# A change to a kernel

A Trainium2 kernel in Tile. Each change is traced through the code before it is run; then its result is given, and at the end why.

## The inputs

From the reference program:

~~~python
D_MODEL = 1024
BATCH = 1
SEQ = 1024
DEPTH = 1
DEC_BATCH = 8
DEC_SEQ = 16
PAST_LEN = 1024
CHUNK = 64
HEAD_DIM = 64
N_HEADS = D_MODEL // HEAD_DIM
N_HEADS_SB = N_HEADS // 2
N_HEADS_CB = N_HEADS - N_HEADS_SB
W_SB = N_HEADS_SB * HEAD_DIM
W_CB = N_HEADS_CB * HEAD_DIM
MIX_WIDTH = W_SB + W_CB
BAND_CHUNKS = 8
BAND = BAND_CHUNKS * CHUNK
REL_MAX = 128
D_FF = -(-8 * D_MODEL // (3 * 256)) * 256
PLE_DIM = 256
QBLOCK = 128
EPS = 1e-6
kernel_name = "hymba_stickbreak_chunkband_stream_step"
_drawn_inputs = setup_inputs
def setup_inputs(seed: int = 0) -> dict:
    key = jax.random.key(seed)
    ks = jax.random.split(key, 24)
    n = jax.random.normal
    f = jnp.float32
    lb = min(BAND, PAST_LEN)
    return {
        "x_prompt": n(ks[0], (BATCH, SEQ, D_MODEL), f),
        "x_sample": n(ks[1], (DEC_BATCH, DEC_SEQ, D_MODEL), f),
        "p_prompt": n(ks[2], (DEPTH, BATCH, SEQ, PLE_DIM), f),
        "p_sample": n(ks[3], (DEPTH, DEC_BATCH, DEC_SEQ, PLE_DIM), f),
        "cache_sb_k": n(ks[4], (DEPTH, DEC_BATCH, PAST_LEN, N_HEADS_SB, HEAD_DIM), f),
        "cache_sb_v": n(ks[5], (DEPTH, DEC_BATCH, PAST_LEN, N_HEADS_SB, HEAD_DIM), f),
        "cache_cb_k": n(ks[6], (DEPTH, DEC_BATCH, lb, N_HEADS_CB, HEAD_DIM), f),
        "cache_cb_v": n(ks[7], (DEPTH, DEC_BATCH, lb, N_HEADS_CB, HEAD_DIM), f),
        "g_mix": 1.0 + 0.05 * n(ks[8], (DEPTH, D_MODEL), f),
        "w_in": n(ks[9], (DEPTH, D_MODEL, 3 * MIX_WIDTH), f) * D_MODEL ** -0.5,
        "rel_table": 0.5 * n(ks[10], (DEPTH, 2 * REL_MAX + 1, N_HEADS_CB), f),
        "g_out_sb": 1.0 + 0.05 * n(ks[11], (DEPTH, W_SB), f),
        "g_out_cb": 1.0 + 0.05 * n(ks[12], (DEPTH, W_CB), f),
        "w_out": n(ks[13], (DEPTH, MIX_WIDTH, D_MODEL), f) * MIX_WIDTH ** -0.5,
        "g_ffn": 1.0 + 0.05 * n(ks[14], (DEPTH, D_MODEL), f),
        "w_gate": n(ks[15], (DEPTH, D_MODEL, D_FF), f) * D_MODEL ** -0.5,
        "w_up": n(ks[16], (DEPTH, D_MODEL, D_FF), f) * D_MODEL ** -0.5,
        "w_down": n(ks[17], (DEPTH, D_FF, D_MODEL), f) * D_FF ** -0.5,
        "g_ple": 1.0 + 0.05 * n(ks[18], (DEPTH, D_MODEL), f),
        "w_ple_gate": n(ks[19], (DEPTH, D_MODEL, D_MODEL), f) * D_MODEL ** -0.5,
        "w_ple_proj": n(ks[20], (DEPTH, PLE_DIM, D_MODEL), f) * PLE_DIM ** -0.5,
        "g_final": 1.0 + 0.05 * n(ks[21], (D_MODEL,), f),
    }
def setup_inputs(seed=0):
    import zlib
    import numpy as np
    out = dict(_drawn_inputs(seed))
    spreads = {}
    factors = {'g_ple': 21.545}
    for name, (base, spread) in spreads.items():
        noise = np.random.default_rng([zlib.crc32(name.encode()), seed]).standard_normal(out[name].shape)
        drawn = base * np.exp(spread * noise) if base else spread * noise
        out[name] = __import__('jax').numpy.asarray(drawn.astype(out[name].dtype))
    for name, factor in factors.items():
        out[name] = (out[name] * factor).astype(out[name].dtype)
    return out
~~~

## The kernel

This version passes the check below. Parts that the changes do not touch are left out, as marked.

~~~python
from contextlib import ExitStack
from itertools import zip_longest
import numpy as np
import concourse.bacc as _bacc
import concourse.bass as bass
import concourse.tile as tile
from concourse import mybir
from concourse._compat import with_exitstack
from concourse.bass_utils import run_bass_kernel_spmd as _run
from concourse.masks import make_identity
F32 = mybir.dt.float32
F32R = mybir.dt.float32r
BF16 = mybir.dt.bfloat16
AF = mybir.ActivationFunctionType
ALU = mybir.AluOpType
AX = mybir.AxisListType
PSUM = bass.MemoryType.PSUM
DRAM = bass.MemoryType.DRAM
P = 128
D = 1024
KT = 8
NP = 8
NT = 9
HD = 64
DFF = 2816
EPS = 1e-6
NEG = -1e30
LATE = 3
OB, TB = 1, 1
def interleave(main, side, ratio):
    due = 0.0
    for _ in main:
        due += ratio
        while due >= 1.0:
            due -= 1.0
            if next(side, "end") == "end":
                due = float("-inf")
    for _ in side:
        pass
@with_exitstack
def tile_hymba_step(
# ... lines 42 to 52 left out
    w_in: bass.AP,
    rel: bass.AP,
    rel_new: bass.AP,
    g_out_sb: bass.AP,
# ... lines 57 to 77 left out
):
    nc = tc.nc
    V, A, G, T = nc.vector, nc.scalar, nc.gpsimd, nc.tensor
    cst = ctx.enter_context(tc.tile_pool(name="cst", bufs=1))
    dram = ctx.enter_context(tc.tile_pool(name="dram", bufs=1, space=DRAM))
    ident = cst.tile([P, P], F32, name="ident")
    make_identity(nc, ident)
    identb = cst.tile([P, P], BF16, name="identb")
    V.tensor_copy(identb, ident)
    maskb = cst.tile([P, P], BF16, name="maskb")
    G.memset(maskb, 0.0)
    G.affine_select(out=maskb, in_=maskb, pattern=[[-1, P]], compare_op=ALU.is_ge, fill=NEG, base=-1,
                    channel_multiplier=1)
    nhalf = cst.tile([P, 16], F32, name="nhalf")
    V.memset(nhalf, -0.5)
    g_out = cst.tile([P, KT], F32, name="g_out")
    zero = cst.tile([P, P], F32, name="zero")
# ... lines 95 to 100 left out
    def mm3(out, ah, al, bh, bl, start, stop):
        T.matmul(out, lhsT=ah, rhs=bh, start=start, stop=False)
        T.matmul(out, lhsT=ah, rhs=bl, start=False, stop=False)
        T.matmul(out, lhsT=al, rhs=bh, start=False, stop=stop)
    def sub(eng, out, a, hi):
        eng.tensor_tensor(out, a, hi.bitcast(F32), op=ALU.subtract)
    def rstd_of(pool, ss, n, scale, tag):
        r = pool.tile([P, n], F32, name="r_" + tag, tag="r_" + tag)
        V.tensor_scalar(r[:, :n], ss, scale, EPS, op0=ALU.mult, op1=ALU.add)
        G.tensor_tensor(r[:, :n], r[:, :n], nhalf[:, :n], op=ALU.pow)
        return r
    def load_row(pool, src, tag):
        t_ = pool.tile([P, D], F32, name="row_" + tag, tag=tag)
        nc.sync.dma_start(t_, src.broadcast_to([P, D]))
        return t_
    class Chunks:
        def __init__(self, pool, pre, width, raws, pairs):
            self.pool, self.pre, self.width, self.raws, self.pairs = pool, pre, width, raws, pairs
        def raw(self, src, k, n):
            r = self.pool.tile([P, self.width], F32, name=self.pre + "raw", tag=self.pre + "raw", bufs=self.raws)
            v = r[:, : k * n].rearrange("p (k n) -> p k n", k=k)
            nc.sync.dma_start(v, src)
            return v
        def pair(self, k, n):
            out = []
            for part in ("hi", "lo"):
                t_ = self.pool.tile([P, self.width], F32R, name=self.pre + part, tag=self.pre + part, bufs=self.pairs)
                out.append(t_[:, : k * n].rearrange("p (k n) -> p k n", k=k))
            return out
        def parts(self, v, k, n, cuts, eng=None):
            h, l = self.pair(k, n)
            s = k // cuts
            for i in range(cuts):
                o = slice(i * s, (i + 1) * s)
                A.copy(h[:, o], v[:, o])
                sub(eng or G, l[:, o], v[:, o], h[:, o])
            return h, l
        def load(self, src, k, n, cuts=2):
            return self.parts(self.raw(src, k, n), k, n, cuts)
    def cols(w, c, n=256):
        return w[:, c * n : (c + 1) * n].rearrange("(k p) c -> p k c", p=P)
    class Transposed:
        def __init__(self):
            self.t = [[[None, None] for g in range(3)] for n in "hl"]
        def add(self, pool, half, name):
            for n in range(2):
                for g in range(3):
                    self.t[n][g][half] = pool.tile([P, KT // 2, 384], F32R, name=f"{name}{'hl'[n]}{g}{half}")
        def rows(self, g, k):
            return [self.t[n][g][k // 4][:, k % 4] for n in range(2)]
        def tok(self, t, k):
            g, o = divmod(t, 3)
            return [v[:, o * P : (o + 1) * P] for v in self.rows(g, k)]
        def dst(self, t, half):
            g, o = divmod(t, 3)
            return [self.t[n][g][half][:, :, o * P : (o + 1) * P] for n in range(2)]
    def transposed(pst, h, hT, t):
        for half in range(2):
            dh, dl = hT.dst(t, half)
            pt = pst.tile([P, 512], F32, name="pt", tag="T")
            for j in range(4):
                c = (half * 4 + j) * P
                T.transpose(pt[:, j * P : (j + 1) * P], h[:, c : c + P], ident)
            pv = pt.rearrange("p (k n) -> p k n", k=4)
            A.copy(dh, pv)
            sub(V, dl, pv, dh)
    def normed(pool, x, g_row, t, bufs=2):
        h = pool.tile([P, D], F32, name="hrow", tag="hrow", bufs=bufs)
        ss = pool.tile([P, 1], F32, name="ss", tag="ss")
        A.activation(h, x, AF.Square, accum_out=ss)
        r = rstd_of(pool, ss, 1, 1.0 / D, "n")
        V.scalar_tensor_tensor(h, x, r[:, 0:1], g_row, op0=ALU.mult, op1=ALU.mult)
        return h
    qkT = [[[dram.tile([4, P, NT * P], F32, name=f"{nm}T{g}{n}") for n in "hl"] for nm in "qk"] for g in range(2)]
    vhl = [dram.tile([2, NT * P, 512], F32, name=f"v{g}") for g in range(2)]
    mixp = [dram.tile([NP * P, P], F32, name=f"mixp{i}") for i in range(8)]
    proj = dram.tile([NT * P, D], F32, name="proj")
    mixs = [dram.tile([8 * P, HD], F32, name=f"mixs{i}") for i in range(2)]
    kv_prompt = {(0, 1): sb_k_p, (0, 2): sb_v_p, (1, 1): cb_k_p, (1, 2): cb_v_p}
    kv_sample = {(0, 1): sb_k_s, (0, 2): sb_v_s, (1, 1): cb_k_s, (1, 2): cb_v_s}
    def qkv_group(grp, ch, hT, stg, pso, pst):
        def parts(n, src, scale=1.0):
            hl = [stg.tile([P, 384], F32R, name=f"st{x}", tag=f"st{x}")[:, :n] for x in "hl"]
            if scale == 1.0:
                A.copy(hl[0], src)
                sub(V, hl[1], src, hl[0])
            else:
                A.activation(hl[0], src, AF.Copy, scale=scale)
                V.scalar_tensor_tensor(hl[1], src, scale, hl[0].bitcast(F32), op0=ALU.mult, op1=ALU.subtract)
            return [x.bitcast(F32) for x in hl]
        def transposed_out(w, c, g, hl):
            for x in range(2):
                nc.sync.dma_start(qkT[grp][w][x][c, :, g * 384 : (g + 1) * 384], hl[x])
        order = [(w, c) for w in (1, 2, 0) for c in range(2)]
        for i, (w, c) in enumerate(order):
                if i == 0:
                    nxt = ch.load(cols(w_in[0], (grp * 3 + w) * 2 + c), KT, 256, 4)
                wh, wl = nxt
                if i + 1 < len(order):
                    w2, c2 = order[i + 1]
                    nxt = ch.load(cols(w_in[0], (grp * 3 + w2) * 2 + c2), KT, 256, 2)
                if w == 0:
                    for pr in range(2):
                        m = slice(pr * P, (pr + 1) * P)
                        for g in range(3):
                            ps = pso.tile([P, 384], F32, name="ps", tag="O")
                            for k in range(KT):
                                mm3(ps, wh[:, k, m], wl[:, k, m], *hT.rows(g, k), k == 0, k == KT - 1)
                            transposed_out(0, c * 2 + pr, g, parts(384, ps, HD**-0.5))
                            yield
                    continue
                for g in range(3):
                    st = stg.tile([P, 3, 256], F32, name="st", tag="st", bufs=2)
                    for o in range(3):
                        ps = pso.tile([P, 256], F32, name="ps", tag="O")
                        for k in range(KT):
                            mm3(ps, *hT.tok(g * 3 + o, k), wh[:, k], wl[:, k], k == 0, k == KT - 1)
                        (V.tensor_copy if o % 2 else A.copy)(st[:, o], ps)
                        if o < 2:
                            yield
                    if w == 1:
                        for pr in range(2):
                            pt = pst.tile([P, 384], F32, name="pt", tag="T")
                            for o in range(3):
                                T.transpose(pt[:, o * P : (o + 1) * P], st[:, o, pr * P : (pr + 1) * P], ident)
                            transposed_out(1, c * 2 + pr, g, parts(384, pt))
                    else:
                        sv = stg.tile([P, 12, 2, HD], F32R, name="sv", tag="sv", bufs=1)
# ... lines 229 to 250 left out
    def decode(ch, dk):
        sel = dk.tile([P, 2, P], F32, name="sel")
        nc.sync.dma_start(sel, consts[:, 0:256].rearrange("p (a b) -> p a b", a=2))
        causal = dk.tile([P, 16], F32, name="causal")
        nc.sync.dma_start(causal, consts[:, 256:272])
        bias = dk.tile([P, 528], F32, name="bias")
        nc.sync.dma_start(bias, rel_new)
        new = {}
        def sample(grp, what):
            if what == "v":
                t_ = dk.tile([P, 2, 4, 2, HD], F32R, name="sv")
                nc.sync.dma_start(t_.bitcast(F32).rearrange("p c h x d -> p c (h x d)"),
                                  vhl[grp][:, NP * P :, :].rearrange("c p n -> p c n"))
                new[grp, what] = [t_[:, :, :, x, :] for x in range(2)]
                return
            for x in range(2):
                t_ = dk.tile([P, 4, P], F32R, name=f"s{what}{x}", tag=f"s{what}{x}")
                nc.sync.dma_start(t_.bitcast(F32), qkT[grp]["qk".index(what)][x][:, :, NP * P :].rearrange("c p n -> p c n"))
                new.setdefault((grp, what), []).append(t_)
# ... lines 270 to 272 left out
        for i in range(2):
            pair = [dk.tile([P, 4, P], F32R, name=f"qbd{i}{j}") for j in range(2)]
# ... lines 275 to 286 left out
        raws, split = {}, {}
        def fetch(i):
            kind, n, c = seq[i]
            grp, b = batch[n]["grp"], batch[n]["b"]
            src = ((cache_sb_k, cache_cb_k) if kind == "k" else (cache_sb_v, cache_cb_v))[grp]
            src = src[0, b, c * 256 : (c + 1) * 256]
            raws[i] = ch.raw(src.rearrange("(n p) h d -> p n (h d)", p=P), 2, 512)
        def prepare(i):
# ... lines 295 to 303 left out
            if c == 0:
# ... lines 305 to 316 left out
                st["w"] = dk.tile([P, nkc[grp] * 256 + 16], F32, name="wdec", tag="w", bufs=2)
# ... lines 318 to 320 left out
            for m in range(2):
                pt = ps["d"].tile([P, 512], F32, name="pt", tag="T")
# ... lines 323 to 335 left out
        def flip(srcs):
            pt = ps["d"].tile([P, 512], F32, name="pt", tag="T")
            for i, src in enumerate(srcs):
                T.transpose(pt[:, i * P : (i + 1) * P], src, ident)
            wt = dk.tile([P, 3, 2, P], F32R, name="wt", tag="wt", bufs=2)[:, : len(srcs)]
            wv = wt.rearrange("p n q (h x i) -> p (n q h) x i", h=4, x=2)
            pv = pt[:, : len(srcs) * P].rearrange("p (m i) -> p m i", i=16)
            A.copy(wv[:, :, 0, :], pv)
            sub(V, wv[:, :, 1, :], pv, wv[:, :, 0, :])
            return wt
        def scores(st, c, kh, kl):
            grp = st["grp"]
            nk = 272 if c == nkc[grp] - 1 else 256
            q, w = st["q"], st["w"][:, c * 256 : c * 256 + nk]
            sc = ps["s"].tile([P, 512], F32, name="sdec", tag="S")[:, :nk]
            for pr in range(4):
                mm3(sc, q[0][:, pr], q[1][:, pr], kh[:, pr], kl[:, pr], pr == 0, pr == 3)
            if grp == 0:
                A.activation(w, sc, AF.Sigmoid)
            else:
                mx = dk.tile([P, 1], F32, name="mx", tag="mx", bufs=4)
                V.tensor_tensor_reduce(w, sc, bias[:, c * 256 : c * 256 + nk], 1.0,
                                       -3e38 if st["mx"] is None else st["mx"], ALU.add, ALU.max, accum_out=mx)
                st["mx"] = mx
        def weights(st):
            n_old = nkc[st["grp"]] * 256
            n_all = n_old + 16
            if st["grp"] == 0:
                w = st["w"]
                G.tensor_tensor(w[:, n_old:], w[:, n_old:], causal, op=ALU.mult)
                keep = dk.tile([P, n_all], F32, name="keep", tag="keep", bufs=1)
                G.tensor_scalar(keep, w, -1.0, 1.0, op0=ALU.mult, op1=ALU.add)
                rev = keep[:, ::-1]
                V.tensor_tensor_scan(rev, rev, zero[:, 0:1].to_broadcast([P, n_all]), 1.0, op0=ALU.mult, op1=ALU.add)
                V.tensor_tensor(w[:, : n_all - 1], w[:, : n_all - 1], keep[:, 1:], op=ALU.mult)
                st["rs"] = None
            else:
                w, mx = st["w"], st["mx"]
                sm = dk.tile([P, 1], F32, name="sm", tag="sm", bufs=2)
                rs = dk.tile([P, 1], F32, name="rs", tag="rs", bufs=2)
                V.tensor_scalar(mx, mx, -1.0, None, op0=ALU.mult)
                A.activation(w, w, AF.Exp, bias=mx, accum_out=sm)
                V.reciprocal(rs, sm)
                st["rs"] = rs
            wn = dk.tile([P, P], F32, name="wn", tag="wn", bufs=2)
# ... lines 381 to 384 left out
        def outputs(st, c, vh, vl, wt):
            if c == 0:
                st["acc"] = ps["a"].tile([P, 2, 256], F32, name="acc", tag="A")
            acc, last = st["acc"], nkc[st["grp"]] - 1
            def add(wt_, vh_, vl_, first, last):
                for q in range(2):
                    s = wt_[:, q]
                    T.matmul(acc[:, q], lhsT=s, rhs=vh_[:, q], start=(first and q == 0), stop=False)
                    T.matmul(acc[:, q], lhsT=s, rhs=vl_[:, q], start=False, stop=(last and q == 1))
            if c == 0:
                add(wt[:, 0], *new[st["grp"], "v"], True, False)
                if st["grp"] == 0 and st["b"] == 7:
                    sample(1, "v")
            for n in range(2):
                add(wt[:, n + (c == 0)], *[v[:, n].rearrange("p (q c) -> p q c", q=2) for v in (vh, vl)], False, c == last and n == 1)
        def finish(st):
            b, acc = st["b"], st["acc"]
            own = dk.tile([P, 2, 64], F32, name="own", tag="own", bufs=2)
            av = acc.rearrange("p q (h d) -> p q h d", h=4)
            for h in range(4):
                s = slice(h * 32, h * 32 + 32)
                (V.tensor_copy if h % 2 else A.copy)(own[s], av[s, :, h, :])
            po = ps["d"].tile([P, 64], F32, name="po", tag="T")
            for q in range(2):
                T.matmul(po, lhsT=sel[:, q], rhs=own[:, q], start=(q == 0), stop=(q == 1))
            ss = dk.tile([P, 1], F32, name="ssd", tag="ssd", bufs=2)
            on = dk.tile([P, 64], F32, name="on", tag="on", bufs=2)
            ow = dk.tile([P, 64], F32, name="ow", tag="ow", bufs=2)
            if st["rs"] is not None:
                V.tensor_scalar(on, po, st["rs"], None, op0=ALU.mult)
            else:
                V.tensor_copy(on, po)
            A.activation(ow, on, AF.Square, accum_out=ss)
            r = rstd_of(dk, ss, 1, 1.0 / HD, "d")
            V.tensor_scalar(ow, on, r[:, 0:1], None, op0=ALU.mult)
            nc.sync.dma_start(mixs[st["grp"]][b * P : (b + 1) * P, :], ow)
        fetch(0)
        fetch(1)
        prepare(0)
        for i, (kind, n, c) in enumerate(seq):
            if i + 2 < len(seq):
                fetch(i + 2)
            late = i + 1 < len(seq) and seq[i + 1][2] == 0 and kind == "k"
            if i + 1 < len(seq) and not late:
                prepare(i + 1)
            h, l, wt = split.pop(i)
            if kind == "k":
                scores(batch[n], c, h, l)
                if c == nkc[batch[n]["grp"]] - 1:
                    weights(batch[n])
            else:
                outputs(batch[n], c, h, l, wt)
                if c == nkc[batch[n]["grp"]] - 1:
                    finish(batch[n])
# ... lines 439 to 441 left out
    def attention(ap_, ps, lag):
        def prepare(p8):
            grp, pr = divmod(p8, 4)
            st = {"pr": pr, "grp": grp}
            if grp:
                st["rs"] = ap_.tile([P, NP, 2], F32, name="rsum", tag="rsum", bufs=2)
            return st
        def head(st, hh):
            grp, pr = st["grp"], st["pr"]
            hs = slice(hh * 64, hh * 64 + 64)
            (qh, ql), (kh, kl) = [[qkT[grp][w][x][pr] for x in range(2)] for w in range(2)]
            hd = {}
            for nm, parts in (("qq", (ql, qh) if hh else (qh, ql)), ("kkh", (kh, kh))):
                t_ = ap_.tile([P, D], F32R, name=nm, tag=nm, bufs=2)
                for i in range(2):
                    nc.sync.dma_start(t_[i * 64 : i * 64 + 64].bitcast(F32), parts[i][hs, :D])
                hd[nm] = t_
            if hh == 0:
                st["kl"] = ap_.tile([P, D], F32R, name="kl", tag="kl", bufs=2)
                nc.sync.dma_start(st["kl"].bitcast(F32), kl[:, :D])
            hd["kl"], hd["qh"] = st["kl"][hs], hd["qq"][hs]
            vv = ap_.tile([P, NP, 2, HD], F32R, name="vv", tag="vv", bufs=2)
            hc = ((pr % 2) * 2 + hh) * P
            nc.sync.dma_start(
                vv.bitcast(F32).rearrange("p t x d -> p t (x d)"),
                vhl[grp][pr // 2, : NP * P, hc : hc + P].rearrange("(t p) n -> p t n", p=P),
            )
            hd["v"] = vv
            if st["grp"]:
                toep = ap_.tile([P, D], F32, name="toep", tag="keepa", bufs=3)[:, :640]
                nc.sync.dma_start(toep, rel[st["pr"] * 2 + hh])
                G.memset(toep[0:64, 576:640], NEG)
                G.memset(toep[64:128, 0:64], NEG)
                hd["toep"] = toep
            st[hh] = hd
        def scores(st, hh, t):
            grp, hd = st["grp"], st[hh]
            kb0 = max(0, t - 4) if grp else 0
            n = (t + 1 - kb0) * P
            w = ap_.tile([P, D], F32, name="w", tag="wa", bufs=lag + 1)[:, :n]
            cut = {5: 384, 6: 512, 7: 512, 8: 512}.get(n // P, n)
            qs = slice(t * P, (t + 1) * P)
            mx = None
            for lo, hi in ((0, cut), (cut, n)):
                if lo == hi:
                    break
                sc = ps["s"].tile([P, 512], F32, name="S", tag="S")[:, : hi - lo]
                kc = slice(kb0 * P + lo, kb0 * P + hi)
                diag = not grp and hi == n
                T.matmul(sc, lhsT=hd["qq"][:, qs], rhs=hd["kkh"][:, kc], start=True, stop=False)
                T.matmul(sc, lhsT=hd["qh"][:, qs], rhs=hd["kl"][:, kc], start=False, stop=not diag)
                if diag:
                    T.matmul(sc[:, hi - lo - P :], lhsT=identb, rhs=maskb, start=False, stop=True)
                if not grp:
                    A.activation(w[:, lo:hi], sc, AF.Sigmoid)
                else:
                    m = ap_.tile([P, 1], F32, name="mxp", tag="mxp", bufs=6)
                    V.tensor_tensor_reduce(w[:, lo:hi], sc, hd["toep"][:, 640 - n + lo : 640 - n + hi], 1.0,
                                           -3e38 if mx is None else mx, ALU.add, ALU.max, accum_out=m)
                    mx = m
            if not grp:
                keep = ap_.tile([P, D], F32, name="keep", tag="keepa", bufs=3)[:, :n]
                V.tensor_scalar(keep, w, -1.0, 1.0, op0=ALU.mult, op1=ALU.add)
                rev = keep[:, ::-1]
                V.tensor_tensor_scan(rev, rev, zero[:, 0:1].to_broadcast([P, n]), 1.0, op0=ALU.mult, op1=ALU.add)
                G.tensor_tensor(w[:, : n - 1], w[:, : n - 1], keep[:, 1:], op=ALU.mult)
            else:
                V.tensor_scalar(mx, mx, -1.0, None, op0=ALU.mult)
                A.activation(w, w, AF.Exp, bias=mx, accum_out=st["rs"][:, t, hh : hh + 1])
            return w
        def flip(st, hh, t, w):
            grp = st["grp"]
            g = t // 2
            kb0 = max(0, t - 4) if grp else 0
            base = max(0, 2 * g - 4) if grp else 0
            if t % 2 == 0:
                st["wt"] = [ap_.tile([P, 8, 256], F32R, name=f"wt{n}", tag=f"wta{n}", bufs=2) for n in "hl"]
            wth, wtl = st["wt"]
            nb = t + 1 - kb0
            for c0 in range(0, nb, 4):
                c1 = min(c0 + 4, nb)
                pt = ps["t"].tile([P, 512], F32, name="pt", tag="T")
                for c in range(c0, c1):
                    T.transpose(pt[:, (c - c0) * P : (c - c0 + 1) * P], w[:, c * P : (c + 1) * P], ident)
                pv = pt[:, : (c1 - c0) * P].rearrange("p (k n) -> p k n", n=P)
                ks = slice(kb0 + c0 - base, kb0 + c1 - base)
                qs = slice((t % 2) * P, (t % 2) * P + P)
                A.copy(wth[:, ks, qs], pv)
                sub(V, wtl[:, ks, qs], pv, wth[:, ks, qs])
            return st["wt"]
        def outputs(st, hh, g, wt):
            wth, wtl = wt
            grp = st["grp"]
            og, gq = divmod(g, 2)
            base = max(0, 2 * g - 4) if grp else 0
            nkb = 2 * g + 2 - base
            if gq == 0:
                st["po"] = ps["o"].tile([P, 512], F32, name="po", tag="O")
            po = st["po"]
            order = [2 * g] + [kb for kb in range(base, 2 * g + 2) if kb != 2 * g]
            for i, kb in enumerate(order):
                c0, c1 = 0, 256
                if kb == 2 * g + 1:
                    c0 = P
                if grp and kb == 2 * g - 4:
                    c1 = P
                vs = st[hh]["v"][:, kb].rearrange("p a d -> p (a d)")
                dst = po[:, gq * 256 + c0 : gq * 256 + c1]
                T.matmul(dst, lhsT=vs, rhs=wth[:, kb - base, c0:c1], start=(i == 0), stop=False)
                T.matmul(dst, lhsT=vs, rhs=wtl[:, kb - base, c0:c1], start=False, stop=(i == nkb - 1))
            if gq == 1:
                if hh == 0 and og == 0:
                    st["ob"] = ap_.tile([P, D], F32, name="ob", tag="ob", bufs=OB)
                own, other = slice(hh * 64, hh * 64 + 64), slice(64 - hh * 64, 128 - hh * 64)
                tmp = ap_.tile([P, 512], F32, name="obt", tag="obt", bufs=TB)
                A.copy(tmp[own], po[other])
                V.tensor_tensor(st["ob"][own, og * 512 : og * 512 + 512], po[own], tmp[own], op=ALU.add)
        def finish(st):
            pr, grp, ob = st["pr"], st["grp"], st["ob"]
            osb = ap_.tile([P, NP, P], F32, name="osb", tag="osb", bufs=1)
            on = ap_.tile([P, NP, P], F32, name="on", tag="on", bufs=1)
            for og in range(2):
                pt = ps["t"].tile([P, 512], F32, name="pt", tag="T")
                for j in range(4):
                    o = (og * 4 + j) * P
                    T.transpose(pt[:, j * P : (j + 1) * P], ob[:, o : o + P], ident)
                h = slice(og * 4, og * 4 + 4)
                A.copy(osb[:, h], pt.rearrange("p (t c) -> p t c", t=4))
                A.activation(on[:, h], osb[:, h], AF.Square)
            ss = ap_.tile([P, 2 * NP], F32, name="sso", tag="sso", bufs=2)
            V.tensor_reduce(ss, on.rearrange("p t (h d) -> p (t h) d", h=2), axis=AX.X, op=ALU.add)
            if grp:
                rs = st["rs"].rearrange("p t h -> p (t h)")
                V.reciprocal(rs, rs)
                V.tensor_tensor(ss, ss, rs, op=ALU.mult)
                V.tensor_tensor(ss, ss, rs, op=ALU.mult)
                r = rstd_of(ap_, ss, 2 * NP, 1.0 / HD, "o")
                G.tensor_tensor(r, r, rs, op=ALU.mult)
            else:
                r = rstd_of(ap_, ss, 2 * NP, 1.0 / HD, "o")
            for og in range(2):
                h, r8 = slice(og * 4, og * 4 + 4), r[:, og * 8 : og * 8 + 8]
                G.tensor_tensor(on[:, h].rearrange("p t (h d) -> p (t h) d", h=2),
                                osb[:, h].rearrange("p t (h d) -> p (t h) d", h=2),
                                r8.unsqueeze(2).broadcast_to([P, 8, HD]), op=ALU.mult)
            nc.sync.dma_start(mixp[grp * 4 + pr][:, :].rearrange("(t p) c -> p t c", p=P), on)
        def run(p8s):
            units = [(pr, hh, t) for pr in p8s for hh in range(2) for t in range(NP)]
            ws, wts = {}, {}
            for i in range(len(units) + lag + 3 + 2):
                if i < len(units):
                    pr, hh, t = units[i]
                    if t == 3:
                        if hh == 0:
                            head(st[pr], 1)
                        elif pr < 7:
                            st[pr + 1] = prepare(pr + 1)
                            head(st[pr + 1], 0)
                    ws[i] = scores(st[pr], hh, t)
                j = i - lag
                if 0 <= j < len(units):
                    pr, hh, t = units[j]
                    wts[j] = flip(st[pr], hh, t, ws.pop(j))
                k = j - 2
                if 0 <= k < len(units):
                    pr, hh, t = units[k]
                    wt = wts.pop(k)
                    if t % 2:
                        outputs(st[pr], hh, t // 2, wt)
                m = k - 1
                if 0 <= m < len(units) and units[m][1:] == (1, NP - 1):
                    finish(st[units[m][0]])
                yield
        st = {0: prepare(0)}
        head(st[0], 0)
        return run
    left, right = ExitStack(), ExitStack()
    ps = {}
    def pool(stack, name, side, bufs=1):
        return stack.enter_context(tc.tile_pool(name=name, bufs=bufs, side=side, reuse_waits="tile"))
    def banks(stack, side, **n):
        for k, m in n.items():
            ps[k] = stack.enter_context(
                tc.tile_pool(name=f"ps_{k}_{len(pool_names)}", bufs=m, space=PSUM, side=side, reuse_waits="tile")
            )
            pool_names.append(k)
    pool_names = []
    def advance(main, side, ratio, steps=None):
        due, n = 0.0, 0
        while steps is None or n < steps:
            if next(main, "end") == "end":
                break
            n += 1
            due += ratio
            while due >= 1.0:
                due -= 1.0
                next(side, None)
        return n
    banks(right, "right", d=2, a=1)
    banks(left, "left", t=2, o=2, s=1)
    ch = Chunks(pool(left, "w1", "left"), "w", 2048, 1, 2)
    hp = pool(left, "h1", "left")
    stg = pool(left, "stg", "left", 2)
    hT = Transposed()
    hT.add(hp, 0, "hT")
    hT.add(hp, 1, "hT")
    with tc.tile_pool(name="x1", bufs=2, side="right") as xp:
        for t in range(NT):
            x = xp.tile([P, D], F32, name="x", tag="x", bufs=4)
            nc.sync.dma_start(x, x_tok[t])
            if t == 0:
                g_row = load_row(xp, g_mix[0:1, :], "grow")
            transposed(ps["t"], normed(xp, x, g_row, t, 3), hT, t)
    for _ in qkv_group(0, ch, hT, stg, ps["o"], ps["t"]):
        pass
    for i, g in enumerate((g_out_sb, g_out_cb)):
        nc.sync.dma_start(g_out[:, i * 4 : i * 4 + 4], g.rearrange("o (k p) -> p (o k)", p=P))
    dstack = ExitStack()
    dp = pool(dstack, "dA", "right")
    dec = decode(Chunks(dp, "d", 1088, 2, 2), dp)
    advance(qkv_group(1, ch, hT, stg, ps["o"], ps["t"]), dec, 0.9)
    left.close()
    banks(left, "left", s=2, t=2, o=1)
    at = pool(left, "at", "left")
    att = attention(at, ps, 3)(range(8))
    pstack = ExitStack()
    pp = pool(pstack, "pp", "left", 2)
    def embed():
        wc = Chunks(pp, "p", 1024, 1, 2)
        wj = [wc.load(w_ple_proj[0][:, c * 512 : c * 512 + 512].rearrange("(k p) c -> p k c", p=P), 2, 512)
              for c in range(2)]
        for t in range(NT):
            pn = pp.tile([P, 256], F32, name="pn", tag="pn")
            nc.sync.dma_start(pn, p_tok[t])
            pt = ps["t"].tile([P, 512], F32, name="pt", tag="T")
            for j in range(2):
                T.transpose(pt[:, j * P : (j + 1) * P], pn[:, j * P : (j + 1) * P], ident)
            pT = [pp.tile([P, 2, P], F32R, name=f"pT{n}", tag=f"pT{n}") for n in "hl"]
            pv = pt[:, :256].rearrange("p (k n) -> p k n", k=2)
            A.copy(pT[0], pv)
            sub(V, pT[1], pv, pT[0])
            for c in range(2):
                ps_ = ps["s"].tile([P, 512], F32, name="pj", tag="S")
                for k in range(2):
                    mm3(ps_, pT[0][:, k], pT[1][:, k], wj[c][0][:, k], wj[c][1][:, k], k == 0, k == 1)
                o = pp.tile([P, 512], F32, name="pjo", tag="pjo", bufs=1)
                A.copy(o, ps_)
                nc.sync.dma_start(proj[t * P : (t + 1) * P, c * 512 : c * 512 + 512], o)
                yield
    def both(a, b, start, ratio):
        due = 0.0
        for n, _ in enumerate(a):
            yield
            if n < start:
                continue
            due += ratio
            while due >= 1.0:
                due -= 1.0
                next(b, None)
    pj = embed()
    advance(both(att, pj, 4, 0.5), dec, 0.4, 4 * 2 * NP)
    for _ in pj:
        pass
    pstack.close()
    advance(att, dec, 0.7, 44)
    for _ in dec:
        pass
    dstack.close()
    right.close()
    hT = Transposed()
    hT.add(pool(ctx, "h3", "right"), 0, "hU")
    xr = pool(ctx, "xr", "right")
    x1 = [xr.tile([P, D], F32, name=f"x1_{t}") for t in range(NT)]
    mp = pool(dstack, "mp", "right", 2)
    wp = Chunks(pool(dstack, "wA", "right"), "w", 1024, 1, 2)
    banks(dstack, "right", m=2)
    ms = [None]
    def mix(k):
        if k % 4 == 0:
            ms[0] = mp.tile([P, 512], F32, name="ms", tag="ms", bufs=1)
            for b in range(8):
                nc.sync.dma_start(ms[0][b * 16 : b * 16 + 16, :].rearrange("p (h d) -> p h d", h=8),
                                  mixs[k // 4][b * P : (b + 1) * P, :].rearrange("(h i) d -> i h d", h=8))
        for g in range(3):
            n = min(3, NP - g * 3)
            m = mp.tile([P, 3, P], F32, name="mixn", tag="mixn", bufs=3)
            nc.sync.dma_start(m[:, :n], mixp[k][g * 384 : g * 384 + n * P, :].rearrange("(t p) c -> p t c", p=P))
            pt = ps["m"].tile([P, 384], F32, name="pt", tag="M")
            for o in range(3):
                t = g * 3 + o
                src = m[:, o] if t < NP else ms[0][:, (k % 4) * P : (k % 4 + 1) * P]
                T.transpose(pt[:, o * P : (o + 1) * P], src, ident)
            h, l = hT.rows(g, k)
            gk = g_out[:, k : k + 1]
            A.activation(h, pt, AF.Copy, scale=gk)
            V.scalar_tensor_tensor(l, pt, gk, h.bitcast(F32), op0=ALU.mult, op1=ALU.subtract)
            yield
    def half_out():
        for k in range(4):
            yield from mix(k)
        for c in range(4):
            wh, wl = wp.load(w_out[0, :512, c * 256 : (c + 1) * 256].rearrange("(k p) c -> p k c", p=P), 4, 256)
            for t in range(NT):
                if c == 0:
                    nc.sync.dma_start(x1[t], x_tok[t])
                acc = ps["m"].tile([P, 256], F32, name="acc", tag="M")
                for k in range(4):
                    mm3(acc, *hT.tok(t, k), wh[:, k], wl[:, k], k == 0, k == 3)
                xs = x1[t][:, c * 256 : (c + 1) * 256]
                V.tensor_tensor(xs, xs, acc, op=ALU.add)
                yield
    side = half_out()
    advance(att, side, 1.5)
    left.close()
    hT.add(pool(ctx, "h3b", "left"), 1, "hU")
    gr = pool(ctx, "gr", "left")
    lstack = ExitStack()
    p3 = pool(lstack, "ph3", "left", 2)
    wo = Chunks(p3, "o", 1024, 1, 4)
    w_b = [
        wo.parts(wo.raw(w_out[0, 512:, c * 256 : c * 256 + 256].rearrange("(k p) c -> p k c", p=P), 4, 256), 4, 256, 1)
        for c in range(4)
    ]
    for k in range(4, 8):
        for _ in mix(k):
            next(side, None)
    for _ in side:
        pass
    dstack.close()
    ch = Chunks(pool(ctx, "w3", "right"), "w", 2048, 2, 2)
    ps_o = ctx.enter_context(tc.tile_pool(name="p3o", bufs=4, space=PSUM, reuse_waits="tile"))
    ps_t = ctx.enter_context(tc.tile_pool(name="p3t", bufs=2, space=PSUM, reuse_waits="tile"))
    g_row = load_row(gr, g_ffn[0:1, :], "grow")
    nxt = ch.load(cols(w_gate[0], 0), KT, 256)
    for t in range(NT):
        for half in range(2):
            acc = ps_o.tile([P, 512], F32, name="acc", tag="O")
            for c in range(2):
                wh, wl = w_b[half * 2 + c]
                for k in range(4):
                    mm3(acc[:, c * 256 : c * 256 + 256], *hT.tok(t, 4 + k), wh[:, k], wl[:, k], k == 0, k == 3)
            xs = x1[t][:, half * 512 : half * 512 + 512]
            V.tensor_tensor(xs, xs, acc, op=ALU.add)
        transposed(ps_t, normed(p3, x1[t], g_row, t), hT, t)
    lstack.close()
    p5 = pool(ctx, "ph5", "left")
    with tc.tile_pool(name="ph4", bufs=2) as p4:
        def gated(cf, w, sg, ready=None):
            wh, wl = ready or ch.load(cols((w_gate, w_up)[w][0], cf), KT, 256)
            if w == 0:
                out = (p4.tile([P, 2, NT * P], F32, name="sg", tag="sg", bufs=1),)
            else:
                out = tuple(p4.tile([P, 2, NT * P], F32R, name=f"act{n}", tag=f"act{n}", bufs=1) for n in "hl")
            for f, g in ((0, 0), (0, 1), (1, 0), (1, 1), (0, 2), (1, 2)):
                    ps = ps_o.tile([P, 384], F32, name="ps", tag="O")
# ... lines 797 to 800 left out
                    t_ = p4.tile([P, 384], F32, name="tmp", tag="tmp")
# ... lines 802 to 809 left out
        def down(cf, act, w, last=None):
            wh, wl = w
            for t in range(NT):
                s = slice(t * P, (t + 1) * P)
                for half in range(2):
                    o = slice(half * 512, half * 512 + 512)
                    ps = ps_o.tile([P, 512], F32, name="ps", tag="O")
                    for f in range(2):
                        mm3(ps, act[0][:, f, s], act[1][:, f, s], wh[:, f, o], wl[:, f, o], f == 0, f == 1)
                    V.tensor_tensor(x1[t][:, o], x1[t][:, o], ps, op=ALU.add)
                if last:
                    last(t)
        def down_weights(cf):
            return ch.load(w_down[0, cf * 256 : (cf + 1) * 256, :].rearrange("(f p) c -> p f c", p=P), 2, D)
        def gate_weights(c):
            return ch.load(cols(w_ple_gate[0], c), KT, 256, 2)
        ss = [p5.tile([P, 4], F32, name=f"ss{t}") for t in range(NT)]
        def gate(c, w, t):
            o = slice(c * 256, (c + 1) * 256)
            pj = p5.tile([P, 256], F32, name="pj", tag="pj", bufs=4)
            nc.sync.dma_start(pj, proj[t * P : (t + 1) * P, o])
            ps = ps_o.tile([P, 256], F32, name="ps", tag="O")
            for k in range(KT):
                mm3(ps, *hT.tok(t, k), w[0][:, k], w[1][:, k], k == 0, k == KT - 1)
            sg = p5.tile([P, 256], F32, name="sgp", tag="sgp", bufs=2)
            A.activation(sg, ps, AF.Sigmoid)
            V.tensor_tensor(sg, sg, pj, op=ALU.mult)
            (V if c == 3 else G).tensor_tensor(x1[t][:, o], x1[t][:, o], sg, op=ALU.add)
            A.activation(sg, x1[t][:, o], AF.Square, accum_out=ss[t][:, c : c + 1])
# ... lines 839 to 848 left out
        def close(t):
            transposed(ps_t, normed(p4, x1[t], g_row, t), hT, t)
            if t >= LATE:
                gate(0, w_g, t - LATE)
# ... lines 853 to 856 left out
    for c in range(1, 4):
        w_g = gate_weights(c)
        for t in range(NT):
            gate(c, w_g, t)
            if c == 2:
                part = p5.tile([P, 1], F32, name="part", tag="part", bufs=NT)
# ... lines 863 to 865 left out
            if c == 3:
                r = p5.tile([P, 1], F32, name="r", tag="r", bufs=4)
# ... lines 868 to 872 left out
INPUTS = (
# ... lines 874 to 877 left out
OUT_SHAPES = (
# ... lines 879 to 882 left out
def _consts():
    c = np.zeros((P, 272), np.float32)
    for h in range(4):
        for x in range(2):
            for i in range(16):
                for q in range(2):
                    c[h * 32 + x * 16 + i, q * P + (q * 4 + h) * 16 + i] = 1.0
    for h in range(8):
        for i in range(16):
            c[h * 16 + i, 256 : 256 + i] = 1.0
    return c
def kernel(**inputs):
# ... lines 895 to 907 left out
    aps = {
        n: nc.dram_tensor(f"in_{n}", a.shape, mybir.dt.from_np(a.dtype), kind="ExternalInput").ap()
        for n, a in arrays.items()
    }
    outs = [
        nc.dram_tensor(f"out_{i}", s, F32, kind="ExternalOutput").ap() for i, s in enumerate(OUT_SHAPES)
# ... lines 914 to 919 left out
~~~

## The check

Each version is built for the chip and then run in the instruction-level simulator with its race detector on. The run must end, and the outputs must be finite and agree with the reference within bounds. A version can fail by a data race, a semaphore race, a deadlock, NaN or inf, wrong values, a read of memory that it has not written, or a refusal by the build. The simulator fills memory that was never written with NaN and refuses most reads of bytes that still belong to an earlier tile. Tile gives a tile its slot at its first write; tiles of one tag take their slots in the order in which the code first writes them, while other ready work may be reordered; a deadlock over slots is found when the kernel is built. The race detector takes semaphore waits and drains, with what follows from them, as order. Queue order serves between TensorE's matmuls and transposes, except in the row-tile case below; on another engine it does not order a compute instruction's write after an earlier compute instruction's read, whatever the distance. It also counts as data races, when nothing orders them, two engines on one PSUM bank and 32-partition quadrant, reads included; two matmuls from different row tiles of one tiling mode into one bank and quadrant; and two Pool instructions in which different Q7 cores both read or both write the same 16 partitions, the cores being counted from each operand's start partition. A wait on an engine's compute instruction covers its earlier compute instructions. Most reads of SBUF or PSUM bytes last written under another tensor's name are refused, padding included.

## Change 1, to the kernel above

~~~diff
--- before.py
+++ after.py
@@ -27,6 +27,7 @@
 NEG = -1e30
 LATE = 3
 OB, TB = 1, 1
+LAG = 4
 def interleave(main, side, ratio):
     due = 0.0
     for _ in main:
@@ -468,7 +469,7 @@
             )
             hd["v"] = vv
             if st["grp"]:
-                toep = ap_.tile([P, D], F32, name="toep", tag="keepa", bufs=3)[:, :640]
+                toep = ap_.tile([P, (7 + hh) * P], F32, name="toep", tag=f"keep{2 + hh}")[:, :640]
                 nc.sync.dma_start(toep, rel[st["pr"] * 2 + hh])
                 G.memset(toep[0:64, 576:640], NEG)
                 G.memset(toep[64:128, 0:64], NEG)
@@ -478,7 +479,7 @@
             grp, hd = st["grp"], st[hh]
             kb0 = max(0, t - 4) if grp else 0
             n = (t + 1 - kb0) * P
-            w = ap_.tile([P, D], F32, name="w", tag="wa", bufs=lag + 1)[:, :n]
+            w = ap_.tile([P, (t + 1) * P], F32, name="w", tag=f"wa{t}")[:, :n]
             cut = {5: 384, 6: 512, 7: 512, 8: 512}.get(n // P, n)
             qs = slice(t * P, (t + 1) * P)
             mx = None
@@ -500,7 +501,7 @@
                                            -3e38 if mx is None else mx, ALU.add, ALU.max, accum_out=m)
                     mx = m
             if not grp:
-                keep = ap_.tile([P, D], F32, name="keep", tag="keepa", bufs=3)[:, :n]
+                keep = ap_.tile([P, (5 + t % 4) * P], F32, name="keep", tag=f"keep{t % 4}")[:, :n]
                 V.tensor_scalar(keep, w, -1.0, 1.0, op0=ALU.mult, op1=ALU.add)
                 rev = keep[:, ::-1]
                 V.tensor_tensor_scan(rev, rev, zero[:, 0:1].to_broadcast([P, n]), 1.0, op0=ALU.mult, op1=ALU.add)
@@ -515,7 +516,7 @@
             kb0 = max(0, t - 4) if grp else 0
             base = max(0, 2 * g - 4) if grp else 0
             if t % 2 == 0:
-                st["wt"] = [ap_.tile([P, 8, 256], F32R, name=f"wt{n}", tag=f"wta{n}", bufs=2) for n in "hl"]
+                st["wt"] = [ap_.tile([P, 6 + g % 2 * 2, 256], F32R, name=f"wt{n}", tag=f"wta{n}{g % 2}") for n in "hl"]
             wth, wtl = st["wt"]
             nb = t + 1 - kb0
             for c0 in range(0, nb, 4):
@@ -532,12 +533,9 @@
         def outputs(st, hh, g, wt):
             wth, wtl = wt
             grp = st["grp"]
-            og, gq = divmod(g, 2)
             base = max(0, 2 * g - 4) if grp else 0
             nkb = 2 * g + 2 - base
-            if gq == 0:
-                st["po"] = ps["o"].tile([P, 512], F32, name="po", tag="O")
-            po = st["po"]
+            po = ps["t"].tile([P, 512], F32, name="pt", tag="T")
             order = [2 * g] + [kb for kb in range(base, 2 * g + 2) if kb != 2 * g]
             for i, kb in enumerate(order):
                 c0, c1 = 0, 256
@@ -546,16 +544,15 @@
                 if grp and kb == 2 * g - 4:
                     c1 = P
                 vs = st[hh]["v"][:, kb].rearrange("p a d -> p (a d)")
-                dst = po[:, gq * 256 + c0 : gq * 256 + c1]
+                dst = po[:, c0:c1]
                 T.matmul(dst, lhsT=vs, rhs=wth[:, kb - base, c0:c1], start=(i == 0), stop=False)
                 T.matmul(dst, lhsT=vs, rhs=wtl[:, kb - base, c0:c1], start=False, stop=(i == nkb - 1))
-            if gq == 1:
-                if hh == 0 and og == 0:
-                    st["ob"] = ap_.tile([P, D], F32, name="ob", tag="ob", bufs=OB)
-                own, other = slice(hh * 64, hh * 64 + 64), slice(64 - hh * 64, 128 - hh * 64)
-                tmp = ap_.tile([P, 512], F32, name="obt", tag="obt", bufs=TB)
-                A.copy(tmp[own], po[other])
-                V.tensor_tensor(st["ob"][own, og * 512 : og * 512 + 512], po[own], tmp[own], op=ALU.add)
+            if hh == 0 and g == 0:
+                st["ob"] = ap_.tile([P, D], F32, name="ob", tag="ob", bufs=OB)
+            own, other = slice(hh * 64, hh * 64 + 64), slice(64 - hh * 64, 128 - hh * 64)
+            tmp = ap_.tile([P, 256], F32, name="obt", tag="obt", bufs=2)
+            A.copy(tmp[own], po[other, :256])
+            V.tensor_tensor(st["ob"][own, g * 256 : g * 256 + 256], po[own, :256], tmp[own], op=ALU.add)
         def finish(st):
             pr, grp, ob = st["pr"], st["grp"], st["ob"]
             osb = ap_.tile([P, NP, P], F32, name="osb", tag="osb", bufs=1)
@@ -661,9 +658,9 @@
     dec = decode(Chunks(dp, "d", 1088, 2, 2), dp)
     advance(qkv_group(1, ch, hT, stg, ps["o"], ps["t"]), dec, 0.9)
     left.close()
-    banks(left, "left", s=2, t=2, o=1)
+    banks(left, "left", s=2, t=3)
     at = pool(left, "at", "left")
-    att = attention(at, ps, 3)(range(8))
+    att = attention(at, ps, LAG)(range(8))
     pstack = ExitStack()
     pp = pool(pstack, "pp", "left", 2)
     def embed():
~~~

### Trace

Step 1. Hunks in order.
- `LAG = 4` is new; `attention(at, ps, LAG)` raises the score-to-flip distance from 3 to 4.
- `toep` leaves tag `keepa` (3 slots) for `keep{2 + hh}`, allocated at (7+hh)*128 columns.
- `w` leaves `wa` (lag+1 slots) for `wa{t}`, with (t+1)*128 columns.
- `keep` leaves `keepa` for `keep{t % 4}`, with (5 + t%4)*128 columns.
- `wt` moves to `wta{n}{g % 2}`, with 6 or 8 blocks.
- `outputs` takes a 256-column result per g from `ps["t"]`, tag `T`; `obt` halves and gets two buffers.
- Banks become s=2, t=3, and `o` is gone.

Step 2. Slot counts. `at = pool(left, "at", "left")` takes the default `bufs=1`, and the new `w`, `keep`, `toep` and `wt` calls give no `bufs`. Each of these tags therefore has exactly one slot.

Step 3. PSUM. The right side still holds d=2 and a=1, and the left side holds 2+3. That is 8 banks, and each tile `[P, 512]` F32 is 2 KiB. It fits. `embed` uses `ps["t"]` and `ps["s"]`, both still present, and no printed line after the attention setup uses `ps["o"]`; later code makes its own `ps_o`.

Step 4. SBUF per partition.
- Before: w 4*4096 = 16384, keepa 3*4096 = 12288, wt 2*2*8192 = 32768, obt 2048, total 63488.
- After: w 512*(1+...+8) = 18432, keep 512*(5+6+7+8) = 13312, wt 2*(6144+8192) = 28672, obt 2*1024 = 2048, total 62464.

The pool shrinks by 1024 bytes, so these hunks create no space failure.

Step 5. Shapes. For group 0, keep at t=4 needs 5 blocks and `keep0` has 5; t=7 needs 8 and `keep3` has 8. For group 1, n is at most 5 blocks, and w has t+1, which suffices at each t. `toep` has 896 or 1024 columns and is cut to 640. For wt, g=2 needs 6 blocks and has 6; g=3 needs 8 in group 0 and has 8, while group 1 with base 2 needs 6. All indices are in bounds.

Step 6. Does `wa{t}` with one slot suffice? Unit i writes it and `flip` at i+4 reads it. The same t returns at unit i+8. In code order the last reader precedes the next first write, so a steady stream causes no cycle by itself.

Step 7. `wt`: g writes at units 2g and 2g+1, `outputs` comes two trips after the odd one, and the same parity returns at flip unit 2g+4. The reader at k = 2g+1 runs with j = 2g+3, before that. This closes.

Step 8. The new `po` use. One accumulation group opens with `start=(i == 0)` on kb = 2g. There kb differs from 2g+1, so c0=0, and from 2g-4, so c1=256. All 256 columns are written first. A.copy reads `po[other, :256]` and VectorE reads `po[own, :256]` afterwards through `tmp`, only written columns. A VectorE instruction with one PSUM and one SBUF input is legal. `ob` is first written at hh=0, g=0, at k = unit 1 of the next pair. `finish` for the old pair ran when m=k-1 was its last unit, at k = unit 0 of the next pair. That is earlier in code, so the single `ob` slot is free in order.

Step 9. Do `toep` and `keep` ever overlap in one tag? Within group 1 no `keep` exists. Toep hh=0 uses `keep2` and hh=1 uses `keep3`. Toep (4,1) is asked for at unit (4,0,3), after the last group 0 keep3 at (3,1,7). Toep (5,0) comes at (4,1,3), after toep (4,0) was last read at (4,0,7). Both are in order.

Step 10. The group boundary remains. The trip for unit (3,1,3), index 59, runs `elif pr < 7`, then `st[pr + 1] = prepare(pr + 1)` and `head(st[pr + 1], 0)`. `prepare(4)` gives grp=1, so `head` allocates toep (4,0) with tag `keep2` and writes it by `nc.sync.dma_start(toep, rel[...])`. The earlier keep2 holder is keep of (3,1,2), already finished in code order, so toep gets the slot.

Step 11. The group 0 units that follow: (3,1,3) uses keep3, t=4 keep0, t=5 keep1, and t=6 is index 62 with 6 % 4 = 2. So `V.tensor_scalar(keep, w, -1.0, 1.0, ...)` for (3,1,6) needs `keep2` while toep (4,0) holds it. Tiles of one tag are first written in code order, so this keep cannot go ahead of toep. It waits for toep's release.

Step 12. When is toep (4,0) released? After all its readers: the `V.tensor_tensor_reduce(w[:, lo:hi], sc, hd["toep"]...)` of units (4,0,0) to (4,0,7), indices 64 to 71. Could those run early, ahead of the waiting keep? Unit (4,0,6) writes its w under tag `wa6`, which has one slot held by w of (3,1,6). That w is released only after `flip` of (3,1,6). The flip reads w after `G.tensor_tensor(w[:, : n - 1], w[:, : n - 1], keep[:, 1:], op=ALU.mult)`, which needs the keep of (3,1,6).

Step 13. The ring is therefore: keep (3,1,6) waits for toep (4,0) to be released; toep waits for the reduce of (4,0,6); that reduce waits for slot `wa6`; `wa6` waits for the flip of (3,1,6); the flip waits for keep (3,1,6). No reordering of ready work opens it. Under the old `keepa` with three slots, toep held one and keeps cycled through the other two, which is why the overlap was harmless there.

Step 14. Other places. `vv` has two slots, and the third tile waits for `outputs` of the older head at k = (hh=0, t=7). With lag 4 this runs at trip (hh=1, t=5), after the allocation at t=3. Those outputs do not depend on the new tile, so no ring forms. `T` with three slots serves flip, po, finish and embed in code order, and each tile is drained by its own copies.

Step 15. Weighing. Space, banks, shapes and PSUM accumulation close. The slot cycle at pair 3 to pair 4 is present on every schedule and should be found when the kernel is built, before any simulated value exists. The forecast is a deadlock over `keep2` and `wa6`.

Verdict before the run: it deadlocks (chance of passing: 3 in 100).

### Result

The version deadlocked.

~~~text
DeadlockException: Deadlock detected!
Tile mixn_10267 (needed by I-10268, InstDMACopy from kernel.py::725) is waiting for a slot of tag 'mixn' (without tag= or offset=, a tile's tag is its name) of pool 'mp' (bufs=3); all of that tag's slots are held by mixn_10188, mixn_10230, mixn_10238.
Tile wraw_11359 (needed by I-11360, InstDMACopy from kernel.py::123) is waiting for a slot of tag 'wraw' (without tag= or offset=, a tile's tag is its name) of pool 'wA' (bufs=1); all of that tag's slots are held by wraw_11118.
Tile whi_11120 (needed by I-11122, InstTensorCopy from kernel.py::136) is waiting for a slot of tag 'whi' (without tag= or offset=, a tile's tag is its name) of pool 'wA' (bufs=2); all of that tag's slots are held by whi_10508, whi_10836.
Tile vv_7919 (needed by I-7920, InstDMACopy from kernel.py::466) is waiting for a slot of tag 'vv' (without tag= or offset=, a tile's tag is its name) of pool 'at' (bufs=2); all of that tag's slots are held by vv_7192, vv_7535.
Tile keep_7699 (needed by I-7700, InstTensorScalarPtr from kernel.py::505) is waiting for a slot of tag 'keep2' of pool 'at' (bufs=1); all of that tag's slots are held by toep_7537.
Tile qq_8362 (needed by I-8363, InstDMACopy from kernel.py::458) is waiting for a slot of tag 'qq' (without tag= or offset=, a tile's tag is its name) of pool 'at' (bufs=2); all of that tag's slots are held by qq_7527, qq_7913.
Tile kkh_8365 (needed by I-8366, InstDMACopy from kernel.py::458) is waiting for a slot of tag 'kkh' (without tag= or offset=, a tile's tag is its name) of pool 'at' (bufs=2); all of that tag's slots are held by kkh_7530, kkh_7916.
Tile kl_9230 (needed by I-9231, InstDMACopy from kernel.py::462) is waiting for a slot of tag 'kl' (without tag= or offset=, a tile's tag is its name) of pool 'at' (bufs=2); all of that tag's slots are held by kl_7533, kl_8368.
[cut]
~~~

## Trying a fix

Steps 10 to 13 found this fault: `keep_7699` is the keep of (3,1,6), and `toep_7537` is the tile of (4,0) holding the one `keep2` slot. The repair must write toep after the last group 0 keep; deferral needs no extra SBUF. The message is cut.

~~~diff
--- before.py
+++ after.py
@@ -469,5 +469,8 @@
             )
             hd["v"] = vv
-            if st["grp"]:
+            st[hh] = hd
+        def scores(st, hh, t):
+            grp, hd = st["grp"], st[hh]
+            if grp and t == 0:
                 toep = ap_.tile([P, (7 + hh) * P], F32, name="toep", tag=f"keep{2 + hh}")[:, :640]
                 nc.sync.dma_start(toep, rel[st["pr"] * 2 + hh])
@@ -475,7 +478,4 @@
                 G.memset(toep[64:128, 0:64], NEG)
                 hd["toep"] = toep
-            st[hh] = hd
-        def scores(st, hh, t):
-            grp, hd = st["grp"], st[hh]
             kb0 = max(0, t - 4) if grp else 0
             n = (t + 1 - kb0) * P
~~~

The toep of (4,0) is now written at unit (4,0,0), after the keeps of (3,1,6) and (3,1,7), so `keep2` and `keep3` pass on in code order. Later toeps follow the last reads of their predecessors. The pool stays at 62464 bytes for the counted tags. `vv` still waits past its request, but on outputs that do not need the new tile. The remaining risk is a fault that the build error hid, in PSUM sharing or a left-out line. Chance of passing: 86 in 100.

The patched version passed the check.

The run confirms that the build and the simulation pass with `toep` requested at t == 0; no chip ran it. The patch cures the fault and keeps the change's tags, but gives up the request of all eight tiles five units early, though only that of (4,0) closed the ring. "The repair must write toep after the last group 0 keep" is too strong: on `keep2`, after (3,1,6) is enough, and a separate tag would also break the ring.

## Why change 1 failed

The rule that decides the case is the check's: tiles of one tag are first written in the order in which the code writes them, and each new `keep` and `toep` tag has one slot. A tile requested ahead of an older phase's tile on that slot must therefore be releasable without that older tile. The visible message has no `wa6` line, so that link comes from the code. Before the change, three `keepa` slots left two for the keeps.

On a chip. The build stops while the instructions are being ordered, so no program exists and nothing reaches a chip.

The trace in hindsight. The forecast was right by the true cause. Steps 10 to 13 decided it, and they hold. The result settles that the builder does not place the later keep ahead of toep. The stalled vv_7919 does not contradict step 14: it likely belongs to head (4,1), and its slots are held by vv_7192 and vv_7535, the first of which likely waits on the stalled pair 3 outputs. The patch moves the toep requests that step 9 places, so its pass does not test that step's order. The pass bears out steps 3 to 8 and 14 as far as the check reaches: no second slot ring, space failure or PSUM fault stood behind the first.

To carry over. When a shared rotating tag is split into one-slot tags indexed by iteration, trace each tile that is prefetched across a phase boundary: list the tiles of the old phase that still need that same tag after the prefetch, and check whether the prefetched tile's release depends on them.
